# A change to a kernel

A Trainium2 kernel in Tile for eight cores. Each change is traced through the code before it is run; then its result is given, and at the end why.

## The inputs

From the reference program:

~~~python
D_MODEL = 1024
BATCH = 1
SEQ = 512
DEPTH = 1
PLE_DIM = 256
CONV_CH = 512
CONV_WIDTH = 31
ATTN_HEADS = 4
ATTN_HD = 64
ATTN_VD = 2 * ATTN_HD
ATTN_QK = ATTN_HEADS * 2 * ATTN_HD
ATTN_W = ATTN_HEADS * ATTN_VD
POOL_CH = 512
POOL_WINDOWS = (2, 4, 8, 16)
POOL_GROUPS = 4
POOL_GC = POOL_CH // POOL_GROUPS
N_BRANCH = 3
D_FF = 4 * D_MODEL
REL_BUCKETS = 32
REL_MAX_DIST = 128
Q_BLOCK = 128
EPS = 1e-6
IN_SPLITS = (CONV_CH, CONV_CH, ATTN_QK, ATTN_QK, ATTN_W, POOL_CH, N_BRANCH * D_MODEL)
D_IN = CONV_CH * 2 + ATTN_QK * 2 + ATTN_W + POOL_CH + N_BRANCH * D_MODEL
kernel_name = "hybrid_gated_conv_diffattn_pool_block"
_drawn_inputs = setup_float32
def setup_float32(seed: int = 0) -> dict:
    key = jax.random.key(0)
    ks = jax.random.split(key, 32)
    f32 = jnp.float32
    def nrm(k, shape, fan_in):
        return jax.random.normal(k, shape, f32) * (fan_in ** -0.5)
    def gain(k, shape):
        return 1.0 + 0.05 * jax.random.normal(k, shape, f32)
    def small(k, shape):
        return 0.02 * jax.random.normal(k, shape, f32)
    L = DEPTH
    return {
        "x": jax.random.normal(ks[0], (BATCH, SEQ, D_MODEL), f32),
        "p": jax.random.normal(ks[1], (DEPTH, BATCH, SEQ, PLE_DIM), f32),
        "rel_bias": 0.5 * jax.random.normal(ks[2], (REL_BUCKETS, ATTN_HEADS), f32),
        "g_pre_mix": gain(ks[3], (L, D_MODEL)),
        "w_in": nrm(ks[4], (L, D_MODEL, D_IN), D_MODEL),
        "conv_dw_w": nrm(ks[5], (L, CONV_WIDTH, 1, CONV_CH), CONV_WIDTH),
        "conv_dw_b": small(ks[6], (L, CONV_CH)),
        "conv_ln_g": gain(ks[7], (L, CONV_CH)),
        "conv_ln_b": small(ks[8], (L, CONV_CH)),
        "w_conv_out": nrm(ks[9], (L, CONV_CH, D_MODEL), CONV_CH),
        "lam_p": 0.1 * jax.random.normal(ks[10], (L, 4, ATTN_HD), f32),
        "subln_g": gain(ks[11], (L, ATTN_VD)),
        "w_attn_out": nrm(ks[12], (L, ATTN_W, D_MODEL), ATTN_W),
        "pool_w": nrm(ks[13], (L, POOL_GROUPS, POOL_GC, POOL_GC), POOL_GC),
        "pool_scale": gain(ks[14], (L, POOL_CH)),
        "w_pool_out": nrm(ks[15], (L, POOL_CH, D_MODEL), POOL_CH),
        "w_out": nrm(ks[16], (L, D_MODEL, D_MODEL), D_MODEL),
        "g_post_mix": gain(ks[17], (L, D_MODEL)),
        "g_pre_mlp": gain(ks[18], (L, D_MODEL)),
        "w_mlp_in": nrm(ks[19], (L, D_MODEL, D_FF), D_MODEL),
        "w_mlp_out": nrm(ks[20], (L, D_FF, D_MODEL), D_FF),
        "g_post_mlp": gain(ks[21], (L, D_MODEL)),
        "w_ple_proj": nrm(ks[22], (L, PLE_DIM, D_MODEL), PLE_DIM),
        "w_ple_gate": nrm(ks[23], (L, D_MODEL, D_MODEL), D_MODEL),
    }
def setup_float32(seed=0):
    import zlib
    import numpy as np
    out = dict(_drawn_inputs(seed))
    spreads = {}
    factors = {'conv_dw_b': 3.995, 'conv_ln_g': 2.897, 'conv_ln_b': 8.0}
    for name, (base, spread) in spreads.items():
        noise = np.random.default_rng([zlib.crc32(name.encode()), seed]).standard_normal(out[name].shape)
        drawn = base * np.exp(spread * noise) if base else spread * noise
        out[name] = __import__('jax').numpy.asarray(drawn.astype(out[name].dtype))
    for name, factor in factors.items():
        out[name] = (out[name] * factor).astype(out[name].dtype)
    return out
def setup_inputs():
    return {k: jnp.asarray(v).astype(jnp.bfloat16) for k, v in setup_float32(0).items()}
~~~

## The kernel

This version passes the check below. Parts that the changes do not touch are left out, as marked.

~~~python
import ml_dtypes
import numpy as np
import concourse.tile as tile
from concourse import bass, mybir
from concourse.libnrt import PhysicalAddress, get_dma_mask_from_physical
from concourse.replica_groups import logical_to_physical_core_id
BF = mybir.dt.bfloat16
F = mybir.dt.float32
A = mybir.AluOpType
AF = mybir.ActivationFunctionType
AX = mybir.AxisListType
S = 512
D = 1024
EPS = 1e-6
ALL = ("core_a", "core_b", "hbm")
OFF_CA, OFF_CB, OFF_Q, OFF_K, OFF_V, OFF_PU, OFF_GL = 0, 512, 1024, 1536, 2048, 2560, 3072
def input_shard_spec():
    return {
        "x": (None, ALL, None),
        "p": (None, None, ALL, None),
        "rel_bias": (None, ("core_a", "core_b")),
        "pool_scale": (None, ("core_a", "core_b")),
        "conv_dw_w": (None, None, None, ALL),
        "conv_dw_b": (None, ALL),
        "w_mlp_in": (None, None, ALL),
        "w_mlp_out": (None, ALL, None),
    }
def _bucket(n):
    if n < 16:
        return n
    v = np.float32(np.log(np.float32(n) / np.float32(16))) / np.float32(np.log(128 / 16)) * np.float32(16)
    return min(16 + int(v), 31)
# ... lines 33 to 52 left out
    bands = np.zeros((8, 128, 272), np.float32)
    for core in range(8):
# ... lines 55 to 66 left out
def kernel(tc, ins, outs):
    nc = tc.nc
    V, SC, PE, GP, SY = nc.vector, nc.scalar, nc.tensor, nc.gpsimd, nc.sync
# ... lines 70 to 73 left out
    c_dr = nc.inline_tensor(c_np, name="cstb")
    bands_dr = nc.inline_tensor(bands_np, name="bands")
    hank = nc.dram_tensor("hankel", [1, 384], BF, kind="Internal")
    sync_dep = mybir.DependencyInfo(mybir.DependencyClass.Sync, mybir.DependencyReason.DATA)
    with tc.sbuf_pool(name="sb", bufs=1) as sb, tc.psum_pool(name="ps", bufs=8) as ps:
        def bank(nm, dt=F):
            return ps.tile([128, 512 if dt == F else 1024], dt, name=nm, tag="bk")
        def T(nm, shape, dt=BF, **kw):
            return sb.tile(shape, dt, name=nm, **kw)
        def tmp(nm):
            return sb.tile([128, 512], F, name=nm, tag="tmp", bufs=3)
        h_src = [T(f"hs{i}", [128, 128]) for i in range(4)]
        h_all = [T(f"ha{i}", [128, 8, 128]) for i in range(4)]
        g_src, g_all = [T(f"gs{i}", [128, 8, 64]) for i in range(3)], T("g_all", [128, 8, 192])
        u_src, u_all = T("u_src", [128, 8, 64]), T("u_all", [128, 8, 64])
        p_src, p_all = T("p_src", [128, 8, 64]), T("p_all", [128, 8, 64])
        o_src, o_all = T("o_src", [128, 8, 64]), T("o_all", [128, 8, 64])
        x1_src = [T(f"x1s{i}", [128, 128]) for i in range(4)]
        x1_all = [T(f"x1a{i}", [128, 8, 128]) for i in range(4)]
        f_src = [T(f"fs{i}", [128, 8, 128 if i < 3 else 64]) for i in range(5)]
        f_all = [T(f"fa{i}", [128, 8, 128 if i < 3 else 64]) for i in range(5)]
        y_src = [T(f"ys{i}", [128, 256]) for i in range(2)]
        y_all = [T(f"ya{i}", [128, 8, 256]) for i in range(2)]
        recv = [*h_all, g_all, u_all, p_all, o_all, *x1_all, *f_all, *y_all]
        with tc.collective(replica_groups=groups, shared_outs=[r[:] for r in recv], sems=len(recv) + 3) as cc, tc.manual_schedule():
            sems = list(cc.sems)
            def a2a(dst, src):
                sem = sems.pop()
                inc = cc.remote_dma_broadcast_einops(dst[:], src, remote_sem=sem, rearrange="R p S f -> S p R f")
                cc.wait_inc(sem, inc, acquire=[dst[:]])
            def gather(dst, src):
                sem = sems.pop()
                inc = cc.remote_dma_broadcast_einops(dst[:], src, remote_sem=sem, repeat="R p f -> S p R f")
                cc.wait_inc(sem, inc, acquire=[dst[:]])
            def memset(nm, shape, v, dt=BF):
                t = T(nm, shape, dt)
                V.memset(t[:], v)
                return t
            b3 = lambda ap, k: ap.rearrange("p (k t) -> p k t", k=k)
            bc = lambda ap, k: ap.unsqueeze(1).to_broadcast([128, k, 64])
            bt = lambda ap, k: ap.unsqueeze(2).to_broadcast([128, k, 64])
            xo, gpre, csa, oh = T("xo", [128, 512]), T("gpre", [128, 512]), T("csa", [128, 320]), T("oh", [33, 384])
            SY.dma_start(out=xo[:], in_=ins["x"][0].rearrange("t (h c) -> (t h) c", h=2))
            SC.preload_act_table_set("natural_log_exp_and_others")
            SC.dma_start(out=csa[:], in_=a_dr[:, 0:320])
            SC.dma_start(out=gpre[:], in_=bass.AP(ins["g_pre_mix"], 0, [[0, 64], [512, 2], [1, 512]]))
            pid = SY.partition_id()
            ident, e2, e2h = csa[:, 0:128], csa[:, 128:256], csa[:, 256:320]
            eh = memset("eh", [128, 2], -0.5, F)
            eps1 = memset("eps1", [128, 1], EPS, F)
            SC.dma_start(out=oh[:], in_=a_dr[0:33, 320:704])
            up = memset("up", [128, 544], 0.0)
            rel = memset("rel", [33, 1], 1.0)
            taps = memset("taps", [16, 128], 0.0)
            rows = memset("rows", [64, 128], 0.0)
            GP.dma_start(out=rel[0:32, :], in_=ins["rel_bias"][:, :])
            GP.dma_start(out=taps[0:16, 0:64], in_=ins["conv_dw_w"][0, 0:31:2, 0, :])
            GP.dma_start(out=taps[0:15, 64:128], in_=ins["conv_dw_w"][0, 1:31:2, 0, :])
            w_in = ins["w_in"][0].rearrange("(k p) f -> p k f", p=128)
            w_in6 = w_in[:, :, 0:3072].rearrange("p k (c f) -> p k c f", c=6)
            wqk, wc = T("wqk", [128, 8, 2, 64]), T("wc", [128, 8, 2, 64])
            wvp, wgl = T("wvp", [128, 8, 192]), T("wgl", [128, 8, 384])
            cst, bands, hsb = T("cst", [128, 384]), T("bands_sb", [128, 272]), T("hsb", [128, 256])
            anti, e_even, e_odd = cst[:, 0:128], cst[:, 128:256], cst[:, 256:384]
            for i in range(2):
                SY.dma_start(out=wqk[:, :, i, :], in_=w_in6[:, :, 2 + i, bass.ds(pid * 64, 64)])
            for i in range(2):
                SY.dma_start(out=wc[:, :, i, :], in_=w_in6[:, :, i, bass.ds(pid * 64, 64)])
            warm = bank("warm")
            def heat(n):
                for _ in range(n):
                    PE.matmul(warm[:], lhsT=up[:, 0:128], rhs=up[:, 0:512], start=True, stop=True)
            heat(5)
            npow = [0]
            def power(o, i, n, scale=None, after=None):
                npow[0] += 1
                rows_ = o.shape[0]
                v = T(f"pw{npow[0]}", [128, n], F)
                if scale is None:
                    V.tensor_scalar(v[0:rows_, :], i, EPS, None, op0=A.add)
                else:
                    V.tensor_scalar(v[0:rows_, :], i, scale, EPS, op0=A.mult, op1=A.add)
                GP.tensor_tensor(o, v[0:rows_, :], eh[0:rows_, 0:n], op=A.pow)
                if after is not None:
                    V.tensor_scalar(o, o, after, None, op0=A.mult)
            xsq, msh = T("xsq", [128, 512]), T("msh", [128, 1], F)
            SC.activation(xsq[:], xo[:], AF.Square, scale=1.0 / 32, accum_out=msh[:])
            pairf = T("pairf", [128, 128], F)
            V.tensor_copy(pairf[:], e2)
            ms_ps = bank("ms_ps")
            PE.matmul(ms_ps[:, 0:1], lhsT=pairf[:], rhs=msh[:], start=True, stop=True)
            rsx = T("rsx", [128, 1], F)
            SC.activation(rsx[:], ms_ps[:, 0:1], AF.Ln, bias=eps1[:])
            SC.activation(rsx[:], rsx[:], AF.Exp, scale=-0.5)
            xg = T("xg", [128, 512])
            V.tensor_tensor(xg[:], xo[:], gpre[:], op=A.mult)
            dgx = T("dgx", [128, 128])
            V.tensor_scalar(dgx[:], ident, rsx[:], None, op0=A.mult)
            heat(1)
            b_ps = bank("b_ps")
            PE.matmul(b_ps[0:1, 0:384], lhsT=rel[:], rhs=oh[:], start=True, stop=True)
            b_row = T("b_row", [1, 384])
            SC.copy(b_row[:], b_ps[0:1, 0:384])
            SC.dma_start(out=hank[:, :], in_=b_row[:])
            ht_ps = bank("ht_ps")
            for c in range(4):
                PE.matmul(ht_ps[:, c * 128:(c + 1) * 128], lhsT=xg[:, c * 128:(c + 1) * 128], rhs=dgx[:], start=True, stop=True)
            for c in range(4):
                src = ht_ps[:, c * 128:(c + 1) * 128].rearrange("p (t h) -> p h t", h=2)
                dst = h_src[c][:].rearrange("p (h t) -> p h t", h=2)
                if c % 2:
                    SC.copy(dst, src)
                else:
                    hs_ins = V.tensor_copy(dst, src)
            SC.preload_act_table_set("exp_and_others")
            for c in range(4):
                gather(h_all[c], h_src[c][:])
            h_of = lambda k: h_all[k % 4][:, :, (k // 4) * 64:(k // 4) * 64 + 64]
            korder = (0, 4, 1, 5, 2, 6, 3, 7)
            ld = SY.dma_start(out=cst[:], in_=c_dr[:, :])
            tc.add_manual_dep(ld.ins, hs_ins.ins.name, sync_dep, reason="exchanges first")
            SY.dma_start(out=hsb[:], in_=bass.AP(hank, 0, [[1, 128], [1, 256]]))
            SY.dma_start(out=wvp[:, :, 128:192], in_=w_in6[:, :, 5, bass.ds(pid * 64, 64)])
            w_last = SY.dma_start(out=wvp[:, :, 0:128], in_=w_in[:, :, bass.ds((pid // 2) * 128 + OFF_V, 128)])
            pw = T("pw", [64, 128])
            SY.dma_start(out=pw[:], in_=ins["pool_w"][0].rearrange("g c d -> (g c) d")[bass.ds(pid * 64, 64), :])
            SY.dma_start(out=bands[:], in_=bands_dr[bass.ds(pid, 1), :, :].rearrange("a p f -> (a p) f"))
            spot, r0 = {}, 0
            for nm in ("conv_dw_b", "conv_ln_g", "conv_ln_b", "pool_scale", "subln_g", "g_post_mix", "g_pre_mlp", "g_post_mlp"):
                if nm == "conv_dw_b":
                    n = 1
                    GP.dma_start(out=rows[0:1, 0:64], in_=ins[nm][0:1, :])
                else:
                    n = ins[nm].shape[1] // 128
                    GP.dma_start(out=rows[r0:r0 + n, :], in_=ins[nm][0].rearrange("(k p) -> k p", p=128))
                spot[nm] = (r0, r0 + n)
                r0 += n
            lamp = T("lamp", [128, 4, 64])
            GP.dma_start(out=lamp[:].rearrange("p a b -> p (a b)"),
                         in_=ins["lam_p"][0].rearrange("a b -> (a b)").unsqueeze(0).partition_broadcast(128).rearrange("p a f -> p (a f)"))
            p_own = T("p_own", [64, 256])
            for t in y_all:
                GP.memset(t[:], 0.0)
            flight = [w_last]
            def held(ins_, n=3):
                if len(flight) >= n:
                    tc.add_manual_dep(ins_.ins, flight[-n].ins.name, sync_dep, reason="keep the DMA queue short")
                flight.append(ins_)
            def load_w(nm, src, kt, n, step, depth=3):
                w = T(nm, [128, kt, n])
                v = src.rearrange("(k p) f -> p k f", p=128)
                for i in range(0, kt, step):
                    held(SY.dma_start(out=w[:, i:i + step, :], in_=v[:, i:i + step, :]), depth)
                return w
            v_gl = w_in[:, :, bass.ds(pid * 384 + OFF_GL, 384)]
            for i in range(0, 8, 2):
                held(SY.dma_start(out=wgl[:, i:i + 2, :], in_=v_gl[:, i:i + 2, :]), 4)
            wpo = load_w("wpo", ins["w_pool_out"][0], 4, D, 1, 4)
            wco = load_w("wco", ins["w_conv_out"][0], 4, D, 1, 4)
# ... lines 233 to 236 left out
            def load_wo(pieces, after=None, n=3):
                for kk, c in pieces:
                    ld = SY.dma_start(out=wo[:, kk:kk + 4, c:c + 256], in_=wo_v[:, kk:kk + 4, c:c + 256])
                    if after is not None:
                        tc.add_manual_dep(ld.ins, after.ins.name, sync_dep, reason="exchanges first")
                    after = None
                    held(ld, n)
# ... lines 244 to 246 left out
            def load_gate(r, n=3):
                for k in r:
                    held(SY.dma_start(out=wpg[:, k, :], in_=wpg_v[:, k, :]), n)
            def load_rest(after):
                w2_v = ins["w_mlp_out"][0].rearrange("(k p) f -> p k f", p=128)
                for k in (4, 6):
                    ld = SY.dma_start(out=w1[:, k:k + 2, :], in_=w1_v[:, k:k + 2, :])
                    if k == 4:
                        tc.add_manual_dep(ld.ins, after.ins.name, sync_dep, reason="exchanges first")
                    held(ld)
                for k in range(4):
                    held(SY.dma_start(out=w2[:, k, :], in_=w2_v[:, k, :]))
                load_gate(range(1, 8))
            qT, kT = memset("qT", [128, S], 0.0), memset("kT", [128, S], 0.0)
            neg512, ones1 = memset("neg512", [128, 128], -1.0 / 512), memset("ones1", [128, 128], 1.0)
            c512, c128 = memset("c512", [128, 1], 1.0 / 512), memset("c128", [128, 1], 1.0 / 128)
# ... lines 263 to 268 left out
            V.tensor_copy(wt[:], tp_ps[:, 0:16])
            dg = T("dg", [128, 16, 64])
            V.tensor_tensor(dg[:], e2h.unsqueeze(1).to_broadcast([128, 16, 64]),
                            wt[:].unsqueeze(2).to_broadcast([128, 16, 64]), op=A.mult)
            xT_ps = bank("xT_ps", BF)
            for c in range(4):
                PE.transpose(xT_ps[:, c * 128:(c + 1) * 128], xo[:, c * 128:(c + 1) * 128], ident)
            xT = T("xT", [128, 512])
            V.tensor_copy(xT[:].rearrange("p (h c t) -> p c h t", h=2, c=4), xT_ps[:, 0:512].rearrange("p (c t h) -> p c h t", h=2, c=4))
            heat(1)
            def block(t, w, m0, m1, r):
                for i in r:
                    PE.matmul(t[:], lhsT=w[:, korder[i], m0:m1], rhs=h_of(korder[i]), start=i == 0, stop=i == 7)
            wqk_f, wc_f = wqk[:].rearrange("p k c f -> p k (c f)"), wc[:].rearrange("p k c f -> p k (c f)")
            qk, cab = bank("qk"), bank("cab")
            for w, t, r in ((wqk_f, qk, (0, 2)), (wc_f, cab, (0, 2)), (wqk_f, qk, (2, 8))):
                block(t, w, 0, 128, range(*r))
            SC.activation(qT[0:64, :], qk[0:64, :], AF.Copy, scale=0.125)
            V.tensor_copy(kT[0:64, :], qk[64:128, :])
            block(cab, wc_f, 0, 128, range(2, 8))
            nm, pr, sm, rc, dgi, s_ps = {}, {}, {}, {}, {}, {}
            def scores(i):
                n = (i + 1) * 128
                s_ps[i] = s = bank("s_ps")
                PE.matmul(s[:, 0:n], lhsT=qT[:, i * 128:(i + 1) * 128], rhs=kT[:, 0:n], start=True, stop=False)
                if i:
                    PE.matmul(s[:, n - 256:n], lhsT=anti, rhs=hsb[:], start=False, stop=True)
                else:
                    PE.matmul(s[:, 0:128], lhsT=anti, rhs=hsb[:, 128:256], start=False, stop=True)
            def rowmax(i):
                n = (i + 1) * 128
                nm[i] = T(f"nm{i}", [128, 1], F)
                V.tensor_reduce(nm[i][:], s_ps[i][:, 0:n], axis=AX.X, op=A.max, negate=True)
            def expo(i):
                n = (i + 1) * 128
                pr[i], sm[i] = T(f"pr{i}", [128, n]), T(f"sm{i}", [128, 1], F)
                SC.activation(pr[i][:], s_ps[i][:, 0:n], AF.Exp, bias=nm[i][:], accum_out=sm[i][:])
            def recip(i):
                rc[i], dgi[i] = T(f"rc{i}", [128, 1], F), T(f"dg{i}", [128, 128])
                V.reciprocal(rc[i][:], sm[i][:])
                V.tensor_scalar(dgi[i][:], ident, rc[i][:], None, op0=A.mult)
            for i in (3, 2, 1, 0):
                scores(i)
            cth = T("cth", [64, S])
            SC.activation(cth[:], cab[64:128, :], AF.Tanh, scale=0.5)
            rowmax(3)
            expo(3)
            V.scalar_tensor_tensor(up[0:64, 30:542], cth[:], 1.0, cab[0:64, :], op0=A.add, op1=A.mult)
            V.tensor_copy(up[64:128, 29:541], up[0:64, 30:542])
            for i in (2, 1, 0):
                rowmax(i)
                expo(i)
                recip(i + 1)
            vp = T("vp", [128, 4, 192])
            vps = {}
            def vp_mm(t):
                vps[t] = bank("vp_ps")
                for i, k in enumerate(korder):
                    for hh in range(2):
                        PE.matmul(vps[t][hh * 64:hh * 64 + 64, 0:192], lhsT=h_of(k)[:, 2 * t + hh, :], rhs=wvp[:, k, :], start=i == 0, stop=i == 7)
            vp_mm(0)
            rt_ps = bank("rt_ps", BF)
            PE.transpose(rt_ps[:, 0:64], rows[:], ident[0:64, 0:64])
            vp_mm(1)
            recip(0)
            cols = T("cols", [128, 64], F)
            V.tensor_copy(cols[:], rt_ps[:, 0:64])
            V.tensor_copy(vp[:, 0, :], vps[0][:, 0:192])
            V.tensor_copy(vp[:, 1, :], vps[1][:, 0:192])
            col = lambda nm: cols[:, spot[nm][0]:spot[nm][1]]
            cv = bank("cv")
            for j in range(16):
                h2 = (j % 2) * 64
                PE.matmul(cv[h2:h2 + 64, :], lhsT=dg[:, j, :], rhs=up[:, 2 * j:2 * j + 512], start=j < 2, stop=j >= 14)
            SC.activation(u_src[:].rearrange("p s t -> p (s t)"), cv[:], AF.Identity, bias=col("conv_dw_b"))
            a2a(u_all, u_src[:])
            lngh, g08 = T("lngh", [128, 8], F), T("g08", [128, 1], F)
            V.tensor_scalar(lngh[:], cols[:, spot["conv_ln_g"][0]:spot["conv_ln_b"][1]], 0.5, None, op0=A.mult)
            V.tensor_scalar(g08[:], col("subln_g"), 0.8, None, op0=A.mult)
            lprod, lsum = T("lprod", [128, 2, 64], F), T("lsum", [128, 2], F)
            V.tensor_tensor(lprod[:], lamp[:, 0:4:2, :], lamp[:, 1:4:2, :], op=A.mult)
            V.reduce_sum(lsum[:], lprod[:], axis=AX.X)
            lexp, nlam = T("lexp", [128, 2], F), T("nlam", [128, 1], F)
            SC.activation(lexp[:], lsum[:], AF.Exp)
            V.tensor_scalar(nlam[:], lexp[:, 1:2], lexp[:, 0:1], -0.2, op0=A.subtract, op1=A.add)
            pts, pt = {}, {}
            def p_mm(i):
                pts[i] = bank("pt_ps")
                for j in range(i + 1):
                    PE.matmul(pts[i][:, j * 128:(j + 1) * 128], lhsT=pr[i][:, j * 128:(j + 1) * 128], rhs=dgi[i][:], start=True, stop=True)
            def p_ev(i):
                n = (i + 1) * 128
                pt[i] = T(f"pt{i}", [128, n])
                if i % 2:
                    SC.copy(pt[i][:], pts[i][:, 0:n])
                else:
                    V.tensor_copy(pt[i][:], pts[i][:, 0:n])
            o_ps = bank("o_ps")
            def pv(i):
                for j in range(i + 1):
                    PE.matmul(o_ps[:, i * 128:(i + 1) * 128], lhsT=vp[:, j, 0:128], rhs=pt[i][:, j * 128:(j + 1) * 128], start=j == 0, stop=j == i)
            p_mm(3)
            p_ev(3)
            vp_mm(2)
            V.tensor_copy(vp[:, 2, :], vps[2][:, 0:192])
            p_mm(2)
            p_ev(2)
            vp_mm(3)
            V.tensor_copy(vp[:, 3, :], vps[3][:, 0:192])
            p_mm(1)
            p_ev(1)
            p_mm(0)
            p_ev(0)
            pv(2)
            pv(1)
            pv(0)
            pv(3)
            usum = T("usum", [128, 64])
            with nc.allow_low_precision("mean operand"):
                V.tensor_reduce(usum[:], u_all[:].rearrange("p r t -> p t r"), axis=AX.X, op=A.add)
            V.tensor_copy(o_src[:].rearrange("p s t -> p (s t)"), o_ps[:])
            a2a(o_all, o_src[:])
            pp = bank("pp")
            for j in range(4):
                bd = bands[:, 0:128] if j else bands[:, 144:272]
                PE.matmul(pp[0:64, j * 128:(j + 1) * 128], lhsT=vp[:, j, 128:192], rhs=bd, start=True, stop=j == 0)
                if j:
                    PE.matmul(pp[0:64, j * 128:j * 128 + 16], lhsT=vp[:, j - 1, 128:192], rhs=bands[:, 128:144], start=False, stop=True)
            p_mix = T("p_mix", [64, 512])
            SC.copy(p_mix[:], pp[0:64, :])
            def bcast(nm, r, by=None):
                d = T(nm + "_d", [64, 64])
                V.tensor_scalar(d[:], ident[0:64, 0:64], r, None, op0=A.mult)
                t = bank(nm)
                PE.matmul(t[:, 0:64], lhsT=by[:] if by is not None else ones1[0:64, :], rhs=d[:], start=True, stop=True)
                return t[:, 0:64]
            gl = {}
            def gate_mm(i, r):
                if i not in gl:
                    gl[i] = bank("gl")
                block(gl[i], wgl, i * 128, (i + 1) * 128, r)
            def gate_act(i):
                act = SC.activation(g_src[i][:], gl[i][:].rearrange("p (s t) -> p s t", s=8), AF.Tanh, scale=0.5)
                sem, dst = sems.pop(), g_all[:, :, i * 64:(i + 1) * 64]
                inc = cc.remote_dma_broadcast_einops(dst, g_src[i][:], remote_sem=sem, rearrange="R p S f -> S p R f")
                cc.wait_inc(sem, inc, acquire=[dst])
                return act
            gate_mm(0, range(4))
            p2 = bank("p2")
            PE.matmul(p2[:], lhsT=pw[:], rhs=p_mix[:], start=True, stop=True)
            SC.activation(p_src[:].rearrange("p s t -> p (s t)"), p2[:], AF.Copy, scale=col("pool_scale"))
            a2a(p_all, p_src[:])
            xc = bank("xc")
            for i in range(4):
                o = xc[:, i * 64:(i + 1) * 64]
                PE.matmul(o, lhsT=e_even, rhs=u_all[:, 2 * i, :], start=True, stop=False)
                PE.matmul(o, lhsT=e_odd, rhs=u_all[:, 2 * i + 1, :], start=False, stop=False)
                PE.matmul(o, lhsT=neg512[:], rhs=usum[:], start=False, stop=True)
            sqc, xcs = T("sqc", [128, 256]), T("xcs", [128, 256], F)
# ... lines 428 to 473 left out
            def project(t, w, act, kt, r=range(8), d0=0):
                for d in r:
                    for k in range(kt):
                        PE.matmul(t[:, (d - d0) * 64:(d - d0 + 1) * 64], lhsT=w[:, k, d * 128:(d + 1) * 128], rhs=act[:, k * 64:(k + 1) * 64], start=k == 0, stop=k == kt - 1)
# ... lines 478 to 495 left out
            def gated(i, m, o, t):
                V.tensor_tensor(m[:, hf[i]], gates[:, o + i * 256:o + 256 + i * 256], t, op=A.mult)
            def plus(i, o, a, b):
                V.tensor_tensor(o[:, hf[i]], a[:, hf[i]], b[:, hf[i]], op=A.add)
# ... lines 500 to 511 left out
            def mo_stat(q):
                for k in (2 * q, 2 * q + 1):
                    PE.matmul(ss[:, 0:64], lhsT=c1024b[:], rhs=msq[:, k * 64:(k + 1) * 64], start=k == 0, stop=k == 7)
            def mo_mm(q, ks):
                for k in ks:
                    for d in (2 * q, 2 * q + 1):
                        PE.matmul(mo[q][:, (d % 2) * 64:(d % 2) * 64 + 64], lhsT=wo[:, k, d * 128:(d + 1) * 128], rhs=mg[:, k * 64:(k + 1) * 64], start=k == 0 and d % 2 == 0, stop=k == 7 and d % 2 == 1)
            def w1_gain(r):
                for k in r:
                    V.tensor_scalar(w1[:, k, :], w1[:, k, :], col("g_pre_mlp")[:, k:k + 1], None, op0=A.mult)
# ... lines 522 to 546 left out
            for k in range(2):
                for hh in range(2):
                    PE.matmul(pj[hh * 64:hh * 64 + 64, :], lhsT=pT[:, k * 64:(k + 1) * 64], rhs=wpp[:, k, hh * 512:(hh + 1) * 512], start=k == 0, stop=k == 1)
            for i in range(4):
                sl = slice(i * 128, (i + 1) * 128)
                V.tensor_tensor(b3(t1[:, sl], 2), b3(mgp[:, sl], 2), bc(r1b[:], 2), op=A.mult)
                x1_ins = V.tensor_tensor(x1_src[i][:], t1[:, sl], xT[:, sl], op=A.add)
                gather(x1_all[i], x1_src[i][:])
            load_rest(x1_ins)
            w1_gain(range(2, 4))
            SC.activation(pjs[:], pj[:], AF.Copy, scale=0.5)
            x1g = tmp("x1g")
            def x1_gate(r):
                for k in r:
                    for hh in range(2):
                        PE.matmul(x1g_ps[hh * 64:hh * 64 + 64, :], lhsT=blk(x1_src, k), rhs=wpg[:, k, hh * 512:(hh + 1) * 512], start=k == 0, stop=k == 7)
            x1g_ps = bank("x1g_ps")
            x1_gate(range(1))
            x1t_ps, s2 = bank("x1t_ps", BF), bank("s2")
            def x1_tr(r):
                for k in r:
                    hh = (k // 4) * 64
                    PE.transpose(x1t_ps[hh:hh + 64, (k % 4) * 128:(k % 4 + 1) * 128], blk(x1_src, k), ident)
            x1_tr(range(4))
            for i in range(4):
                SC.activation(x1sq[:, i * 128:(i + 1) * 128], x1_src[i][:], AF.Square)
            xs2 = xcs
            GP.tensor_tensor(xs2[:], x1sq[:, 0:256], x1sq[:, 256:512], op=A.add)
            for n in (128, 64):
                GP.tensor_tensor(xs2[:, 0:n], xs2[:, 0:n], xs2[:, n:2 * n], op=A.add)
            SC.preload_act_table_set("exp_and_others")
            a_sb = T("a_sb", [128, 4, 512])
            hid = [bank(f"hid{b}") for b in range(4)]
            def h_mm(b, k):
                rhs = x1_all[k // 2][:, :, (k % 2) * 64:(k % 2) * 64 + 64]
                PE.matmul(hid[b][:], lhsT=w1[:, k, b * 128:(b + 1) * 128], rhs=rhs, start=k == 0, stop=k == 7)
            for k in range(4):
                for b in range(4):
                    h_mm(b, k)
                if k == 1:
                    x1_tr(range(4, 8))
            V.tensor_tensor(c1[:], x1t_ps[:, 0:512], pjs[:], op=A.add)
            w1_gain(range(4, 8))
            for b in range(4):
                for k in range(4, 8):
                    h_mm(b, k)
                rl = sb.tile([128, 512], BF, name="rl", bufs=2)
                SC.activation(rl[:], hid[b][:], AF.Relu)
                V.tensor_tensor(a_sb[:, b, :], rl[:], rl[:], op=A.mult)
            for hh in (0, 64):
                PE.matmul(s2[hh:hh + 64, 0:1], lhsT=xs2[:, 0:64], rhs=c1024f[:], start=True, stop=True)
            v2, e3 = T("v2", [128, 1], F), T("e3", [128, 1], F)
            V.tensor_scalar(v2[:], s2[:, 0:1], EPS, None, op0=A.add)
            V.scalar_tensor_tensor(e3[:], v2[:], EPS, v2[:], op0=A.mult, op1=A.mult)
            fsq, fg = T("fsq", [128, 512]), T("fg", [128, 512])
            fsum = {}
# ... lines 603 to 621 left out
            def f_red(i):
                n = 64 * len(pieces[i])
                if i < 4:
                    t = T("fsum", [128, 128], F, bufs=2)
                    V.tensor_reduce(t[:, 0:n], f_all[i][:].rearrange("p r f -> p f r"), axis=AX.X, op=A.add)
                else:
                    t = bank("fsum")
                    for r in range(8):
                        PE.matmul(t[:, 0:n], lhsT=ident, rhs=f_all[i][:, r, :], start=r == 0, stop=r == 7)
                fst[i] = t
            def f_post(i):
                n, o, t = 64 * len(pieces[i]), pieces[i][0] * 64, fst[i]
                SC.activation(fsq[:, o:o + n], t[:, 0:n], AF.Square)
                V.tensor_tensor(b3(fg[:, o:o + n], n // 64), b3(t[:, 0:n], n // 64), bt(col("g_post_mlp")[:, pieces[i][0]:pieces[i][-1] + 1], n // 64), op=A.mult)
            def f_stat(i):
                for k in pieces[i]:
                    for hh in (0, 64):
                        PE.matmul(s3[hh:hh + 64, 0:1], lhsT=fsq[:, k * 64:(k + 1) * 64], rhs=c1024[:], start=k == 0, stop=k == 7)
            def f_gate(i, halves=(0, 1)):
                for q in halves:
                    for k in pieces[i]:
                        for hh in range(2):
                            c = hh * 512 + q * 256
                            PE.matmul(fgg[q][hh * 64:hh * 64 + 64, 0:256], lhsT=fg[:, k * 64:(k + 1) * 64], rhs=wpg[:, k, c:c + 256], start=k == 0, stop=k == 7)
            def f_tr(i):
                for k in pieces[i]:
                    hh = (k // 4) * 64
                    PE.transpose(fgt[hh:hh + 64, (k % 4) * 128:(k % 4 + 1) * 128], fg[:, k * 64:(k + 1) * 64], ident)
            def f_use(i):
                f_stat(i)
                f_gate(i)
                f_tr(i)
# ... lines 654 to 679 left out
            v3, r3 = T("v3", [128, 1], F), T("r3", [128, 1], F)
            V.tensor_scalar(v3[:], s3[:, 0:1], e3[:], None, op0=A.add)
            GP.tensor_tensor(r3[:], v3[:], eh[:, 0:1], op=A.pow)
            f_tr(4)
            x1_gate(range(4, 8))
            for q in range(2):
                SC.copy(x1g[:, q * 256:(q + 1) * 256], x1g_ps[:, q * 256:(q + 1) * 256])
                for i in (3, 4):
                    f_gate(i, (q,))
            pre, gt, pr2, x2 = tmp("pre"), T("gt", [128, 512]), T("pr2y", [128, 512]), T("x2", [128, 512])
            fs_ = m3
            hv = [slice(0, 256), slice(256, 512)]
            for i, sl in enumerate(hv):
                SC.activation(fs_[:, sl], fgt[:, sl], AF.Copy, scale=r3[:])
                GP.tensor_tensor(x2[:, sl], fs_[:, sl], c1[:, sl], op=A.add)
                V.scalar_tensor_tensor(pre[:, sl], fgg[i][:, 0:256], r3[:], x1g[:, sl], op0=A.mult, op1=A.add)
            ov = out[0].rearrange("(r t) (h n) -> h t r n", t=64, h=2)
            for i, sl in enumerate(hv):
                SC.activation(gt[:, sl], pre[:, sl], AF.Tanh, scale=0.5)
                V.tensor_tensor(pr2[:, sl], gt[:, sl], pjs[:, sl], op=A.mult)
                V.tensor_tensor(y_src[i][:], pr2[:, sl], x2[:, sl], op=A.add)
            y_sems = [sems.pop() for _ in range(2)]
            for arm in tc.SwitchCoreId([mybir.EngineType.Pool], n=256):
                me = arm.logical % 8
                core = [PhysicalAddress.from_phys(logical_to_physical_core_id(arm.logical - me + r, arm.node_id_4), node_id=arm.node_id_4) for r in range(8)]
                masks = [get_dma_mask_from_physical(c.phys, core[0].phys) for c in core]
                for i in range(2):
                    if me:
                        cc.remote_dma(y_all[i][:, me, :], y_src[i][:], remote_sem=y_sems[i], pid=core[0].pnc, routing_id=core[0].rid, dma_engine_mask=masks[me])
                    else:
                        cc.wait_inc(y_sems[i], sum(bin(m).count("1") for m in masks[1:]), acquire=[y_all[i][:]])
            for i, sl in enumerate(hv):
                for hh in range(2):
                    GP.dma_start(out=out[0, 0:64, hh * 512 + sl.start:hh * 512 + sl.stop], in_=y_src[i][hh * 64:hh * 64 + 64, :])
            for i, sl in enumerate(hv):
                for hh in range(2):
                    (SC if hh else SY).dma_start(out=ov[hh][:, 1:8, sl], in_=y_all[i][hh * 64:hh * 64 + 64, 1:8, :])
~~~

## The check

Each version is built for the chip and then run in the instruction-level simulator with its race detector on. The run must end, and the outputs must be finite and agree with the reference within bounds. A version can fail by a data race, a semaphore race, a deadlock, NaN or inf, wrong values, a read of memory that it has not written, or a refusal by the build. The simulator fills memory that was never written with NaN and refuses most reads of bytes that still belong to an earlier tile. Tile gives a tile its slot at its first write; tiles of one tag take their slots in the order in which the code first writes them, while other ready work may be reordered; a deadlock over slots is found when the kernel is built.

## Change 1, to the kernel above

~~~diff
--- before.py
+++ after.py
@@ -94,7 +94,8 @@
         f_all = [T(f"fa{i}", [128, 8, 128 if i < 3 else 64]) for i in range(5)]
         y_src = [T(f"ys{i}", [128, 256]) for i in range(2)]
         y_all = [T(f"ya{i}", [128, 8, 256]) for i in range(2)]
-        recv = [*h_all, g_all, u_all, p_all, o_all, *x1_all, *f_all, *y_all]
+        vp, vw = T("vp", [128, 4, 128]), T("vw", [128, 4, 128])
+        recv = [vp, *h_all, g_all, u_all, p_all, o_all, *x1_all, *f_all, *y_all]
         with tc.collective(replica_groups=groups, shared_outs=[r[:] for r in recv], sems=len(recv) + 3) as cc, tc.manual_schedule():
             sems = list(cc.sems)
             def a2a(dst, src):
@@ -109,6 +110,11 @@
                 t = T(nm, shape, dt)
                 V.memset(t[:], v)
                 return t
+            def arms():
+                for arm in tc.SwitchCoreId([mybir.EngineType.Pool], n=256):
+                    me = arm.logical % 8
+                    core = [PhysicalAddress.from_phys(logical_to_physical_core_id(arm.logical - me + r, arm.node_id_4), node_id=arm.node_id_4) for r in range(8)]
+                    yield me, core, lambda i, j: get_dma_mask_from_physical(core[i].phys, core[j].phys)
             b3 = lambda ap, k: ap.rearrange("p (k t) -> p k t", k=k)
             bc = lambda ap, k: ap.unsqueeze(1).to_broadcast([128, k, 64])
             bt = lambda ap, k: ap.unsqueeze(2).to_broadcast([128, k, 64])
@@ -132,7 +138,7 @@
             w_in = ins["w_in"][0].rearrange("(k p) f -> p k f", p=128)
             w_in6 = w_in[:, :, 0:3072].rearrange("p k (c f) -> p k c f", c=6)
             wqk, wc = T("wqk", [128, 8, 2, 64]), T("wc", [128, 8, 2, 64])
-            wvp, wgl = T("wvp", [128, 8, 192]), T("wgl", [128, 8, 384])
+            wvp, wgl = T("wvp", [128, 8, 128]), T("wgl", [128, 8, 384])
             cst, bands, hsb = T("cst", [128, 384]), T("bands_sb", [128, 272]), T("hsb", [128, 256])
             anti, e_even, e_odd = cst[:, 0:128], cst[:, 128:256], cst[:, 256:384]
             for i in range(2):
@@ -193,8 +199,8 @@
             ld = SY.dma_start(out=cst[:], in_=c_dr[:, :])
             tc.add_manual_dep(ld.ins, hs_ins.ins.name, sync_dep, reason="exchanges first")
             SY.dma_start(out=hsb[:], in_=bass.AP(hank, 0, [[1, 128], [1, 256]]))
-            SY.dma_start(out=wvp[:, :, 128:192], in_=w_in6[:, :, 5, bass.ds(pid * 64, 64)])
-            w_last = SY.dma_start(out=wvp[:, :, 0:128], in_=w_in[:, :, bass.ds((pid // 2) * 128 + OFF_V, 128)])
+            SY.dma_start(out=wvp[:, :, 0:64], in_=w_in6[:, :, 4, bass.ds(pid * 64, 64)])
+            w_last = SY.dma_start(out=wvp[:, :, 64:128], in_=w_in6[:, :, 5, bass.ds(pid * 64, 64)])
             pw = T("pw", [64, 128])
             SY.dma_start(out=pw[:], in_=ins["pool_w"][0].rearrange("g c d -> (g c) d")[bass.ds(pid * 64, 64), :])
             SY.dma_start(out=bands[:], in_=bands_dr[bass.ds(pid, 1), :, :].rearrange("a p f -> (a p) f"))
@@ -212,8 +218,6 @@
             GP.dma_start(out=lamp[:].rearrange("p a b -> p (a b)"),
                          in_=ins["lam_p"][0].rearrange("a b -> (a b)").unsqueeze(0).partition_broadcast(128).rearrange("p a f -> p (a f)"))
             p_own = T("p_own", [64, 256])
-            for t in y_all:
-                GP.memset(t[:], 0.0)
             flight = [w_last]
             def held(ins_, n=3):
                 if len(flight) >= n:
@@ -283,9 +287,10 @@
             qk, cab = bank("qk"), bank("cab")
             for w, t, r in ((wqk_f, qk, (0, 2)), (wc_f, cab, (0, 2)), (wqk_f, qk, (2, 8))):
                 block(t, w, 0, 128, range(*r))
-            SC.activation(qT[0:64, :], qk[0:64, :], AF.Copy, scale=0.125)
-            V.tensor_copy(kT[0:64, :], qk[64:128, :])
-            block(cab, wc_f, 0, 128, range(2, 8))
+            SC.copy(kT[0:64, :], qk[64:128, :])
+            for lo, hi in ((384, 512), (0, 384)):
+                SC.activation(qT[0:64, lo:hi], qk[0:64, lo:hi], AF.Copy, scale=0.125)
+            block(cab, wc_f, 0, 128, range(2, 6))
             nm, pr, sm, rc, dgi, s_ps = {}, {}, {}, {}, {}, {}
             def scores(i):
                 n = (i + 1) * 128
@@ -307,50 +312,48 @@
                 rc[i], dgi[i] = T(f"rc{i}", [128, 1], F), T(f"dg{i}", [128, 128])
                 V.reciprocal(rc[i][:], sm[i][:])
                 V.tensor_scalar(dgi[i][:], ident, rc[i][:], None, op0=A.mult)
-            for i in (3, 2, 1, 0):
+            scores(3)
+            block(cab, wc_f, 0, 128, range(6, 8))
+            for i in (2, 1, 0):
                 scores(i)
             cth = T("cth", [64, S])
+            rowmax(3)
             SC.activation(cth[:], cab[64:128, :], AF.Tanh, scale=0.5)
-            rowmax(3)
             expo(3)
+            def v_mm(t):
+                vps = bank("vp_ps")
+                for i, k in enumerate(korder):
+                    for hh in range(2):
+                        PE.matmul(vps[hh * 64:hh * 64 + 64, 0:128], lhsT=h_of(k)[:, 2 * t + hh, :], rhs=wvp[:, k, :], start=i == 0, stop=i == 7)
+                V.tensor_copy(vw[:, t, :], vps[:, 0:128])
             V.scalar_tensor_tensor(up[0:64, 30:542], cth[:], 1.0, cab[0:64, :], op0=A.add, op1=A.mult)
             V.tensor_copy(up[64:128, 29:541], up[0:64, 30:542])
-            for i in (2, 1, 0):
-                rowmax(i)
-                expo(i)
-                recip(i + 1)
-            vp = T("vp", [128, 4, 192])
-            vps = {}
-            def vp_mm(t):
-                vps[t] = bank("vp_ps")
-                for i, k in enumerate(korder):
-                    for hh in range(2):
-                        PE.matmul(vps[t][hh * 64:hh * 64 + 64, 0:192], lhsT=h_of(k)[:, 2 * t + hh, :], rhs=wvp[:, k, :], start=i == 0, stop=i == 7)
-            vp_mm(0)
+            v_mm(0)
+            rowmax(2)
+            expo(2)
+            v_mm(1)
+            recip(3)
+            rowmax(1)
+            expo(1)
+            v_mm(2)
+            recip(2)
+            v_mm(3)
+            v_sem = sems.pop()
+            for me, core, mask in arms():
+                half = lambda r: vp[:, :, (r % 2) * 64:(r % 2) * 64 + 64]
+                mate = me ^ 1
+                cc.remote_dma(half(me), vw[:, :, 0:64], remote_sem=v_sem, pid=core[mate].pnc, routing_id=core[mate].rid, dma_engine_mask=mask(me, mate))
+                GP.tensor_copy(half(me), vw[:, :, 0:64])
+                cc.wait_inc(v_sem, bin(mask(mate, me)).count("1"), acquire=[half(mate)])
+            rowmax(0)
+            expo(0)
+            recip(1)
+            recip(0)
             rt_ps = bank("rt_ps", BF)
             PE.transpose(rt_ps[:, 0:64], rows[:], ident[0:64, 0:64])
-            vp_mm(1)
-            recip(0)
             cols = T("cols", [128, 64], F)
             V.tensor_copy(cols[:], rt_ps[:, 0:64])
-            V.tensor_copy(vp[:, 0, :], vps[0][:, 0:192])
-            V.tensor_copy(vp[:, 1, :], vps[1][:, 0:192])
             col = lambda nm: cols[:, spot[nm][0]:spot[nm][1]]
-            cv = bank("cv")
-            for j in range(16):
-                h2 = (j % 2) * 64
-                PE.matmul(cv[h2:h2 + 64, :], lhsT=dg[:, j, :], rhs=up[:, 2 * j:2 * j + 512], start=j < 2, stop=j >= 14)
-            SC.activation(u_src[:].rearrange("p s t -> p (s t)"), cv[:], AF.Identity, bias=col("conv_dw_b"))
-            a2a(u_all, u_src[:])
-            lngh, g08 = T("lngh", [128, 8], F), T("g08", [128, 1], F)
-            V.tensor_scalar(lngh[:], cols[:, spot["conv_ln_g"][0]:spot["conv_ln_b"][1]], 0.5, None, op0=A.mult)
-            V.tensor_scalar(g08[:], col("subln_g"), 0.8, None, op0=A.mult)
-            lprod, lsum = T("lprod", [128, 2, 64], F), T("lsum", [128, 2], F)
-            V.tensor_tensor(lprod[:], lamp[:, 0:4:2, :], lamp[:, 1:4:2, :], op=A.mult)
-            V.reduce_sum(lsum[:], lprod[:], axis=AX.X)
-            lexp, nlam = T("lexp", [128, 2], F), T("nlam", [128, 1], F)
-            SC.activation(lexp[:], lsum[:], AF.Exp)
-            V.tensor_scalar(nlam[:], lexp[:, 1:2], lexp[:, 0:1], -0.2, op0=A.subtract, op1=A.add)
             pts, pt = {}, {}
             def p_mm(i):
                 pts[i] = bank("pt_ps")
@@ -363,22 +366,30 @@
                     SC.copy(pt[i][:], pts[i][:, 0:n])
                 else:
                     V.tensor_copy(pt[i][:], pts[i][:, 0:n])
+            p_mm(3)
+            p_ev(3)
+            cv = bank("cv")
+            for j in range(16):
+                h2 = (j % 2) * 64
+                PE.matmul(cv[h2:h2 + 64, :], lhsT=dg[:, j, :], rhs=up[:, 2 * j:2 * j + 512], start=j < 2, stop=j >= 14)
+            for i in (2, 1, 0):
+                p_mm(i)
+                p_ev(i)
+            SC.activation(u_src[:].rearrange("p s t -> p (s t)"), cv[:], AF.Identity, bias=col("conv_dw_b"))
+            a2a(u_all, u_src[:])
+            lngh, g08 = T("lngh", [128, 8], F), T("g08", [128, 1], F)
+            V.tensor_scalar(lngh[:], cols[:, spot["conv_ln_g"][0]:spot["conv_ln_b"][1]], 0.5, None, op0=A.mult)
+            V.tensor_scalar(g08[:], col("subln_g"), 0.8, None, op0=A.mult)
+            lprod, lsum = T("lprod", [128, 2, 64], F), T("lsum", [128, 2], F)
+            V.tensor_tensor(lprod[:], lamp[:, 0:4:2, :], lamp[:, 1:4:2, :], op=A.mult)
+            V.reduce_sum(lsum[:], lprod[:], axis=AX.X)
+            lexp, nlam = T("lexp", [128, 2], F), T("nlam", [128, 1], F)
+            SC.activation(lexp[:], lsum[:], AF.Exp)
+            V.tensor_scalar(nlam[:], lexp[:, 1:2], lexp[:, 0:1], -0.2, op0=A.subtract, op1=A.add)
             o_ps = bank("o_ps")
             def pv(i):
                 for j in range(i + 1):
-                    PE.matmul(o_ps[:, i * 128:(i + 1) * 128], lhsT=vp[:, j, 0:128], rhs=pt[i][:, j * 128:(j + 1) * 128], start=j == 0, stop=j == i)
-            p_mm(3)
-            p_ev(3)
-            vp_mm(2)
-            V.tensor_copy(vp[:, 2, :], vps[2][:, 0:192])
-            p_mm(2)
-            p_ev(2)
-            vp_mm(3)
-            V.tensor_copy(vp[:, 3, :], vps[3][:, 0:192])
-            p_mm(1)
-            p_ev(1)
-            p_mm(0)
-            p_ev(0)
+                    PE.matmul(o_ps[:, i * 128:(i + 1) * 128], lhsT=vp[:, j, :], rhs=pt[i][:, j * 128:(j + 1) * 128], start=j == 0, stop=j == i)
             pv(2)
             pv(1)
             pv(0)
@@ -391,9 +402,9 @@
             pp = bank("pp")
             for j in range(4):
                 bd = bands[:, 0:128] if j else bands[:, 144:272]
-                PE.matmul(pp[0:64, j * 128:(j + 1) * 128], lhsT=vp[:, j, 128:192], rhs=bd, start=True, stop=j == 0)
+                PE.matmul(pp[0:64, j * 128:(j + 1) * 128], lhsT=vw[:, j, 64:128], rhs=bd, start=True, stop=j == 0)
                 if j:
-                    PE.matmul(pp[0:64, j * 128:j * 128 + 16], lhsT=vp[:, j - 1, 128:192], rhs=bands[:, 128:144], start=False, stop=True)
+                    PE.matmul(pp[0:64, j * 128:j * 128 + 16], lhsT=vw[:, j - 1, 64:128], rhs=bands[:, 128:144], start=False, stop=True)
             p_mix = T("p_mix", [64, 512])
             SC.copy(p_mix[:], pp[0:64, :])
             def bcast(nm, r, by=None):
@@ -574,6 +585,8 @@
             GP.tensor_tensor(xs2[:], x1sq[:, 0:256], x1sq[:, 256:512], op=A.add)
             for n in (128, 64):
                 GP.tensor_tensor(xs2[:, 0:n], xs2[:, 0:n], xs2[:, n:2 * n], op=A.add)
+            for t in y_all:
+                GP.memset(t[:], 0.0)
             SC.preload_act_table_set("exp_and_others")
             a_sb = T("a_sb", [128, 4, 512])
             hid = [bank(f"hid{b}") for b in range(4)]
@@ -699,15 +712,12 @@
                 V.tensor_tensor(pr2[:, sl], gt[:, sl], pjs[:, sl], op=A.mult)
                 V.tensor_tensor(y_src[i][:], pr2[:, sl], x2[:, sl], op=A.add)
             y_sems = [sems.pop() for _ in range(2)]
-            for arm in tc.SwitchCoreId([mybir.EngineType.Pool], n=256):
-                me = arm.logical % 8
-                core = [PhysicalAddress.from_phys(logical_to_physical_core_id(arm.logical - me + r, arm.node_id_4), node_id=arm.node_id_4) for r in range(8)]
-                masks = [get_dma_mask_from_physical(c.phys, core[0].phys) for c in core]
+            for me, core, mask in arms():
                 for i in range(2):
                     if me:
-                        cc.remote_dma(y_all[i][:, me, :], y_src[i][:], remote_sem=y_sems[i], pid=core[0].pnc, routing_id=core[0].rid, dma_engine_mask=masks[me])
+                        cc.remote_dma(y_all[i][:, me, :], y_src[i][:], remote_sem=y_sems[i], pid=core[0].pnc, routing_id=core[0].rid, dma_engine_mask=mask(me, 0))
                     else:
-                        cc.wait_inc(y_sems[i], sum(bin(m).count("1") for m in masks[1:]), acquire=[y_all[i][:]])
+                        cc.wait_inc(y_sems[i], sum(bin(mask(r, 0)).count("1") for r in range(1, 8)), acquire=[y_all[i][:]])
             for i, sl in enumerate(hv):
                 for hh in range(2):
                     GP.dma_start(out=out[0, 0:64, hh * 512 + sl.start:hh * 512 + sl.stop], in_=y_src[i][hh * 64:hh * 64 + 64, :])
~~~

### Trace

1. The hunks, in order.
   - `recv` gains `vp`; `vp` and `vw` become [128, 4, 128] tiles; sems go from 19+3 to 20+3.
   - `arms()` is a generator around `SwitchCoreId`.
   - `wvp` shrinks to 128 columns, filled by two DMAs from `w_in6` groups 4 and 5.
   - The `y_all` memsets move after the `xs2` sums.
   - The `kT` copy moves to ScalarE, `qT` is written in two slices, and the `cab` block splits at 6.
   - `scores`, `rowmax` and `expo` are reordered; `v_mm` replaces `vp_mm`; the pair exchange is added with `v_sem`.
   - `cv` and its followers move below `p_mm(3)`; `pv` reads `vp`, the pool matmuls read `vw`.
   - The last switch uses `arms()`.

2. Columns. `w_in6` group 4 starts at 4*512 = 2048 = `OFF_V`, so core `pid` loads V columns `pid*64..+64`. The old load was `(pid // 2) * 128 + OFF_V`, 128 wide. For pid 5 the old load covered 256..383 and the new one covers 320..383, the upper half, which is `half(5)` = columns 64..127. Core 4 loads 256..319, `half(4)` = 0..63. The joined `vp` equals the old columns 0:128. Group 5 lands in `wvp[:, :, 64:128]`, so `vw[:, j, 64:128]` is the old `vp[:, j, 128:192]`.

3. Space. `vp` was 4*192*2 = 1536 bytes; the two tiles now take 2048. `wvp` gives back 8*64*2 = 1024. The net is 512 bytes less per partition.

4. Is there a semaphore left for `v_sem`? Printed pops: 4 for h, u/p/o 3, gates 3, x1 4, y 2, which makes 16. The f exchanges sit in lines left out (f_mm); one per `f_all` tile would give 21. The change adds one pop and one element, so whatever margin existed is unchanged.

5. The generator. `for me, core, mask in arms()` runs each body while `SwitchCoreId` is suspended inside that arm, so instructions go into the right arm. The lambda reads `core` during that same trip. In the last switch, `mask(me, 0)` is the old `masks[me]`, and the sum over 1..7 is the old sum.

6. The exchange counts. Core 2: `mate` = 3. It sends `vw[:, :, 0:64]` into `half(2)` of core 3's `vp` with `mask(2, 3)` and waits for popcount of `mask(3, 2)`. Core 3 sends with `mask(3, 2)`. One sender, one wait, one semaphore per core: no other increment can satisfy the wait. Core 7 pairs with 6, still within `core[0..7]`. Shapes are [128, 4, 64] on both sides.

7. Can the exchange race? On core 2, the incoming write covers columns 64..127 of each t and the local `GP.tensor_copy(half(me), ...)` covers 0..63: disjoint. `vp` has no earlier use, and its tag is its own. The mate cannot write before this core is live, because its `v_mm` needs the h gather from every core. Who orders `pv`? The local half is a tracked Pool write and the remote half carries `acquire=[half(mate)]`, the form that orders `y_all` before the SP and ACT output DMAs in the final switch. `vw` is written by VectorE for t = 0..3 before the switch, and never again, so the DMA source is stable.

8. Can two Pools wait on each other? Each arm sends, copies, then waits. The send needs only local `vw`, which needs `h_all` and `wvp`. Neither core's send lies behind the other's wait. The later `a2a(u_all)` comes after the switch on every core.

9. Operand rules. `GP.tensor_copy` reads and writes SBUF only; the Trainium skill's PSUM page bars GpSimd from PSUM, and neither side is there. `SC.copy(kT[0:64], qk[64:128])` shifts partitions as `cth` from `cab[64:128]` already does on ScalarE, and SBUF bf16 output is legal.

10. Partial writes. `scores(3)` reads `qT[:, 384:512]`, written first; `scores(2)`, `(1)` and `(0)` read within 0..384, written by the second slice. Rows 64..127 come from the memset. `cab` receives i = 0,1 then 2..5 then 6,7: start at 0, stop at 7, each once, while `scores(3)` goes to another bank. Its reader `cth` comes after all eight.

11. PSUM slots. After qk and cab the order of first writes is s3, s2, s1, s0, four vp_ps, rt, pt3, cv, pt2, pt1, pt0, o_ps. Before `v_mm(0)`, cab plus four scores may hold five. v0, v1, v2 fill eight; v3 needs one release. VectorE releases v0 after `rowmax(3)` and the two `up` writes, which need ScalarE's `cth` and hence finished matmuls. Next come `rowmax(2)`, v1's copy, `recip(3)`; all need work TensorE has already issued. s0 is held until `expo(0)`, after the switch in text, but ScalarE and VectorE do not need the Pool for it. pt3 is drained by ScalarE, cv by the `u_src` activation after `p_ev(1)`, which needs pt1 only; pt2 is drained by VectorE. Live around pt0: cv, pt2, pt1, pt0 and older ones draining. No cycle.

12. Values and order in attention. `recip(3)` follows `expo(3)`, `recip(2)` follows `expo(2)`, `recip(1)` and `recip(0)` follow `expo(0)`; each `dgi[i]` exists before `p_mm(i)`. All four `pt` exist before `pv(2)`. In `o_ps` each `pv(i)` group finishes before the next starts; by the Trainium skill's PSUM page a start clears bits and not data, so finished columns stay. `v_mm` runs two interleaved groups on partitions 0..63 and 64..127, different quadrants, as that page permits. `cols` is written before the `u_src` bias and `lngh`. `cv` needs `up`, written before `v_mm(0)`'s copy.

13. The moved memset. Core 0's `y_all` receives remote writes from cores 1..7. Could one arrive before the memset? The senders' `y_src` depends on `r3`, hence on all f pieces including those from core 0. Those depend on core 0's `a_sb`, made after the memset in the text. The f sends are left out, but an exchange issued from the Pool would follow the memset on that queue. Queue order alone is not completion: the Trainium skill's GPSIMD page says later Pool instructions may begin while cores still write. Here the path also goes through five f exchanges, receipt on the peers, two tanh halves and a y send, and Pool instructions such as `r3`. The memset was unordered by any explicit local wait earlier too, so the same kind of chain must carry it; this remains the residual risk. The readers of zeros on cores 1..7 are output DMAs with a tracked dependence on the memset.

14. Weighing. No certain fault on the printed lines. The riskiest new access is `pv` reading the mate's half of `vp`, closed by `cc.wait_inc(v_sem, bin(mask(mate, me)).count("1"), acquire=[half(mate)])`, with matched counts and disjoint local writes. Second is the later memset, ordered through core 0's f sends. The forecast is a pass.

Verdict before the run: it passes the check (chance of passing: 77 in 100).

### Result

The version was refused by the build.

~~~text
AssertionError: expected contiguous dims after the partition dim: ap=[[512, 128], [128, 4], [1, 64]]
~~~

## Trying a fix

The message rejects an access pattern with row 512, four blocks of step 128 and runs of 64: 128 partitions, then dims that do not merge, since 64 is not 128. `vp` and `vw` have rows of 4 * 128 = 512, so both `half(me)` and `vw[:, :, 0:64]` in the added `cc.remote_dma` have exactly this pattern; the message does not say which operand was checked. Step 6 compared shapes only. The final switch sends `y_all[i][:, me, :]` and `y_src[i][:]`, which are contiguous per partition, so no other printed `cc.remote_dma` has the slip. A repair that keeps `cc.remote_dma` must make both operands contiguous. Sending one `t` at a time gives a single run of 64 on each side and keeps the operand layout of `pv`; the announced count must then cover four sends.

~~~diff
--- before.py
+++ after.py
@@ -343,7 +343,8 @@
                 half = lambda r: vp[:, :, (r % 2) * 64:(r % 2) * 64 + 64]
                 mate = me ^ 1
-                cc.remote_dma(half(me), vw[:, :, 0:64], remote_sem=v_sem, pid=core[mate].pnc, routing_id=core[mate].rid, dma_engine_mask=mask(me, mate))
+                for t in range(4):
+                    cc.remote_dma(half(me)[:, t, :], vw[:, t, 0:64], remote_sem=v_sem, pid=core[mate].pnc, routing_id=core[mate].rid, dma_engine_mask=mask(me, mate))
                 GP.tensor_copy(half(me), vw[:, :, 0:64])
-                cc.wait_inc(v_sem, bin(mask(mate, me)).count("1"), acquire=[half(mate)])
+                cc.wait_inc(v_sem, 4 * bin(mask(mate, me)).count("1"), acquire=[half(mate)])
             rowmax(0)
             expo(0)
~~~

Each send now has the pattern [[512, 128], [1, 64]] on both sides, the form of the accepted `y_all` send. Four sends from the one mate give four times the popcount, and one wait covers all of them, so no partial count is read. Space and semaphores are unchanged. The strided `acquire` resembles the `g_all` slices already accepted. The moved `y_all` memset, hidden by the refusal, remains the main risk, with the PSUM order behind it. Chance of passing: 72 in 100.

The patched version failed with a data race.

~~~text
concourse.bass_interp.WorkerRaceCondition: Worker process crashed during simulation: 1 (exit code 1)
Worker 1 raised bass_rust.RaceCondition: Multi-core race on ya0_138: prior op issued by core 0, current op issued by core 5 (detected on core 0)
WRITE(ya0_138) without proper synchronization with prior op WRITE(ya0_138) which is core 0 Pool instruction #24, but this WRITE is only synchronized with core 0 Pool instructions through #23.
Prior Instruction I-2481 :  PL Memset out=[dt.bfloat16@ya0_138_set:[[2048, 128], [1, 2048]]] mode=Const constant=0  update:S[Pool_88]++1 layer=timed_kernel
[cut]
~~~

### A second try, on top of the first

The first try's fault is gone: the build accepts the four sends, and another fault that the refusal hid now shows. Core 5 writes `ya0` on core 0, and the prior op is core 0's Pool instruction #24, the Memset of `ya0` over [2048, 128]. The write is ordered only after core 0's Pool instructions through #23; the rest is cut. Change 1 moved `GP.memset(t[:], 0.0)` from before `flight = [w_last]` to after the `xs2` sums, so #23 is likely the last of those sums. Nothing that core 0 sends afterwards reads `y_all`, and an exchange merely issued later on the Pool does not show that the memset completed; steps 13 and 14 relied on that. A repair can put both memsets before Pool work whose completion the peers do learn of. The original place does so and passed; only this line is restored.

~~~diff
--- before.py
+++ after.py
@@ -219,4 +219,6 @@
                          in_=ins["lam_p"][0].rearrange("a b -> (a b)").unsqueeze(0).partition_broadcast(128).rearrange("p a f -> p (a f)"))
             p_own = T("p_own", [64, 256])
+            for t in y_all:
+                GP.memset(t[:], 0.0)
             flight = [w_last]
             def held(ins_, n=3):
@@ -587,6 +589,4 @@
             for n in (128, 64):
                 GP.tensor_tensor(xs2[:, 0:n], xs2[:, 0:n], xs2[:, n:2 * n], op=A.add)
-            for t in y_all:
-                GP.memset(t[:], 0.0)
             SC.preload_act_table_set("exp_and_others")
             a_sb = T("a_sb", [128, 4, 512])
~~~

Both memsets now come many Pool instructions before #23, through which the reported write was already ordered, and the original kernel passed with them there. `y_all` has its own tiles and no other early writer, so no space or count changes. The pair exchange stays as patched. What remains is a fault that the race hid, in the last output switch or in the values; the run had already reached the final sends of core 5, so most of the kernel is behind it. Chance of passing: 88 in 100.

The patched version passed the check.

The run confirms both repairs together: four contiguous sends from each core to its mate and the early memsets pass the check, though not run on a chip. The patch cures both faults for the check and gives up only the later place of the `y_all` memsets. "steps 13 and 14 relied on that" is false of step 13, which says that queue order is not completion. That nothing sent later reads `y_all`, and what #23 is, were guesses touching left-out lines.

## Why change 1 failed

The deciding rule for the refusal comes from the message: after the partition dim, the pattern must be one contiguous run. Before the change, the only printed `cc.remote_dma` sent `y_all[i][:, me, :]` from `y_src[i][:]`, 256 adjacent elements per partition on each side.

The second fault has another rule. A write from another core must be ordered after the local write's own completion, through something that the sender has waited for. Being ordered after an earlier Pool instruction does not cover a later one, and neither does a send that merely stands behind the memset on the queue. `cc.wait_inc` on core 0 gives no help: it orders core 0's later accesses, not its earlier memset against the peers. Before the change the memsets stood ahead of `flight = [w_last]`, so a later Pool instruction whose completion the peers' writes do follow also covered them. By moving them, the change took them out of that cover.

On a chip. The build refuses this version, so no program exists and nothing reaches a chip.

The trace in hindsight. Step 6 closed the send with "Shapes are [128, 4, 64] on both sides". It compared shapes and never wrote out strides. Step 9, headed operand rules, tested `GP.tensor_copy` and the ScalarE copies but not the operands of `cc.remote_dma`. The strided destination `g_all[:, :, i * 64:(i + 1) * 64]` is no precedent for the send, because it goes to `remote_dma_broadcast_einops`, a different call.

Step 8 treated `cc.wait_inc` as something a Pool could stand behind; by default it executes nothing and holds no engine, so its no-deadlock result stands for a simpler reason.

Step 13 named the late Pool memset of `y_all` as the residual risk, and the first try's run showed it to be a race. The step was right that queue order is not completion, but then argued that the same kind of chain must carry the memset in both places. The place matters, because a chain covers only the Pool instructions up to the one whose completion it carries. Step 14 went too far in calling the memset "ordered through core 0's f sends". Its "No certain fault on the printed lines" is false too: the refused send and the row length of its tiles are both printed.

To carry over. When a `cc.remote_dma` operand becomes a column window of a wider tile, write out its [step, count] pairs and check that the dims after the partition form one contiguous run; equal shapes do not show this. When a local write to a buffer that peers fill is moved later, find the wait that carries its completion, or that of a later compute instruction on the same engine, to the senders; queue order before a send is not one.
